# A change to a kernel

A Trainium2 kernel in Tile. Each change is traced through the code before it is run; then its result is given, and at the end why.

## The reference

~~~python
import numpy as np
def setup_inputs():
    batch, seq, dim = 32, 512, 1024
    return {
        "x": np.random.randn(batch, seq, dim).astype(np.float32),
    }
def reference(x: np.ndarray) -> np.ndarray:
    return np.sum(x, axis=-1).astype(np.float32)
import numpy as _np_drawn
_drawn = setup_inputs
def setup_inputs():
    _np_drawn.random.seed(54002051)
    return _drawn()
~~~

## The kernel

This version passes the check below.

~~~python
import concourse.bass as bass
import concourse.tile as tile
from concourse import bass_utils, mybir
F32 = mybir.dt.float32
ADD = mybir.AluOpType.add
COPY = mybir.ActivationFunctionType.Copy
X = mybir.AxisListType.X
BLOCKS = (113, 15)
G = 16
BUFS = 3
ACT_ROWS = 7
CUT = 576
CUTS = (0, 9, 13, 15)
EARLY = 2
def row_sums(nc, x: bass.AP, out: bass.AP):
    P = nc.NUM_PARTITIONS
    x_flat = x.flatten_outer_dims()
    R, D = x_flat.shape
    C = R // P
    assert R % P == 0 and C == sum(BLOCKS)
    out_flat = out.rearrange("a (b c) -> (a b c)", c=1)
    xs, outs = [], []
    r0 = 0
    for n in BLOCKS:
        xs.append(x_flat[r0 : r0 + P * n].rearrange("(p c) d -> p (c d)", p=P))
        outs.append(out_flat[r0 : r0 + P * n].rearrange("(p c) -> p c", p=P))
        r0 += P * n
    def sbuf(name, n):
        return nc.alloc_sbuf_tensor(name, [P, n], F32)
    xt = [sbuf(f"xt{i}", G * D) for i in range(BUFS)]
    lead = sbuf("lead", D)
    tail = sbuf("tail", D + 16)
    pairs = [sbuf(f"pairs{i}", D // 2) for i in range(3)]
    sums = [sbuf(f"res{i}", n) for i, n in enumerate(BLOCKS)]
    x_z, res_z = xs[0], sums[0]
    Z = BLOCKS[0]
    z0 = Z - G
    names = [f"slot{i}" for i in range(BUFS)] + ["first", "piece0", "piece1", "piece2", "tail0"]
    names += ["tail1", "vec", "act", "early_store", "store"]
    sems = {n: nc.alloc_semaphore(n) for n in names}
    slots = [sems[f"slot{i}"] for i in range(BUFS)]
    vec, act = sems["vec"], sems["act"]
    numbers = [s.num for s in sems.values()]
    assert numbers == list(range(numbers[0], numbers[0] + len(numbers)))
    count = {"vec": 0, "act": 0}
    def rows_dve(t, j, n, res, c):
        nc.vector.tensor_reduce(
            out=res[:, c : c + n],
            in_=t[:, j * D : (j + n) * D].rearrange("p (j d) -> p j d", d=D),
            axis=X,
            op=ADD,
        ).then_inc(vec, 1)
        count["vec"] += 1
    def rows_act(t, j, n, res, c):
        for i in range(n):
            v = t[:, (j + i) * D : (j + i + 1) * D]
            nc.scalar.activation(
                out=v, in_=v, func=COPY, accum_out=res[:, c + i : c + i + 1]
            ).then_inc(act, 1)
            count["act"] += 1
    def pairs_dve(t, a, b, acc, pairs):
        h = (a + b) // 2
        nc.vector.tensor_tensor_reduce(
            out=pairs[:, 0 : h - a], in0=t[:, a:h], in1=t[:, h:b], scale=1.0, scalar=0.0,
            op0=ADD, op1=ADD, accum_out=acc,
        ).then_inc(vec, 1)
        count["vec"] += 1
    groups = []
    for k, n in enumerate(BLOCKS):
        c = 1 if k == 0 else 0
        end = z0 if k == 0 else n
        while c < end:
            m = min(G, end - c)
            groups.append((k, c, m))
            c += m
    n_bufs = len(groups)
    freed = {}
    loads = [(0, lead[:, :], xs[0][:, 0:D], sems["first"])]
    for b, (k, c, m) in enumerate(groups):
        loads.append((b, xt[b % BUFS][:, 0 : m * D], xs[k][:, c * D : (c + m) * D], slots[b % BUFS]))
    last = xt[n_bufs % BUFS]
    for k, (i, j) in enumerate(zip(CUTS, CUTS[1:])):
        loads.append((n_bufs, last[:, i * D : j * D], x_z[:, (z0 + i) * D : (z0 + j) * D], sems[f"piece{k}"]))
    for k, (i, j, gap) in enumerate(((0, CUT, 0), (CUT, D, 16))):
        e = (Z - 1) * D
        loads.append((0, tail[:, i + gap : j + gap], x_z[:, e + i : e + j], sems[f"tail{k}"]))
    nc.vector.memset(tail[:, CUT + 15 : CUT + 16], 0.0).then_inc(vec, 1)
    count["vec"] += 1
    nc.vector.wait_ge(sems["first"], 16)
    rows_dve(lead, 0, 1, sums[0], 0)
    for b, (k, c, m) in enumerate(groups):
        a = ACT_ROWS if b == n_bufs - 1 else 0
        nc.vector.wait_ge(slots[b % BUFS], 16 * (b // BUFS + 1))
        rows_dve(xt[b % BUFS], 0, m - a, sums[k], c)
        freed[b] = count["vec"]
        if a:
            nc.scalar.wait_ge(slots[b % BUFS], 16 * (b // BUFS + 1))
            rows_act(xt[b % BUFS], m - a, a, sums[k], c + m - a)
    body_vec, body_act = count["vec"], count["act"]
    for k in range(2):
        i, j = CUTS[k], CUTS[k + 1]
        h = (j - i) // 2
        nc.vector.wait_ge(sems[f"piece{k}"], 16)
        rows_dve(last, i, h, res_z, z0 + i)
        nc.scalar.wait_ge(sems[f"piece{k}"], 16)
        rows_act(last, i + h, j - i - h, res_z, z0 + i + h)
    nc.scalar.wait_ge(sems["piece2"], 16)
    rows_act(last, 14, 1, res_z, z0 + 14)
    nc.vector.wait_ge(sems["piece2"], 16)
    pairs_dve(last, 13 * D, 14 * D, res_z[:, z0 + 13 : z0 + 14], pairs[2])
    nc.vector.wait_ge(sems["tail0"], 16)
    pairs_dve(tail, 0, CUT, tail[:, CUT + 14 : CUT + 15], pairs[0])
    nc.vector.wait_ge(vec, count["vec"])
    nc.vector.engine_nop()
    nc.vector.wait_ge(sems["tail1"], 16)
    pairs_dve(tail, CUT + 14, D + 16, res_z[:, Z - 1 : Z], pairs[1])
    for b, dst, src, s in loads:
        if b >= BUFS:
            nc.sync.wait_ge(vec, freed[b - BUFS])
        nc.sync.dma_start(out=dst, in_=src).then_inc(s, 16)
    nc.sync.wait_ge(sems["piece2"], 16)
    nc.sync.wait_ge(vec, body_vec)
    nc.sync.wait_ge(act, body_act)
    for k, n in enumerate(BLOCKS):
        end = z0 if k == 0 else n
        nc.sync.dma_start(out=outs[k][:, 0:end], in_=sums[k][:, 0:end]).then_inc(sems["early_store"], 16)
    nc.sync.wait_ge(vec, count["vec"])
    nc.sync.wait_ge(act, count["act"])
    nc.sync.dma_start(out=outs[0][:, z0:Z], in_=res_z[:, z0:Z]).then_inc(sems["store"], 16)
    nc.sync.wait_ge(sems["early_store"], 16 * len(BLOCKS))
    nc.sync.sem_clear(range(numbers[0], sems["store"].num))
    nc.sync.wait_ge(sems["store"], 16).then_inc(sems["store"], -16)
def kernel_body(tc: tile.TileContext, x: bass.AP, out: bass.AP):
    tc.close()
    tc.compile()
    nc = tc.nc
    row_sums(nc, x, out)
    sp = mybir.EngineType.SP
    fn = nc.m.functions[0]
    entry, body = None, None
    for blk in fn.blocks:
        ops = [i for i in blk.instructions if i.engine == sp]
        if entry is None:
            entry = blk
        elif any(i.opcode == "DMACopy" for i in ops):
            body = blk
            break
    code = list(body.instructions)
    loads = [i for i in code if i.engine == sp and i.opcode == "DMACopy"][:EARLY]
    for load in loads:
        assert not load.sync_info.on_wait
        code.remove(load)
    body.instructions = code
    code = list(entry.instructions)
    at = next(k for k, i in enumerate(code) if i.engine == sp and i.opcode == "Drain")
    code[at:at] = loads
    entry.instructions = code
_INS = ['x']
_OUTS = [((32, 512), 'float32')]
def kernel(**inputs):
    import numpy as _np
    import concourse.bacc as _bacc
    import concourse.tile as _tile
    from concourse import mybir as _mybir
    from concourse.bass_utils import run_bass_kernel_spmd as _run
    nc = _bacc.Bacc("TRN2", target_bir_lowering=False, num_devices=1)
    arrays, args = {}, []
    for name in _INS:
        a = _np.ascontiguousarray(inputs[name])
        if a.dtype.kind in "iu":
            a = a.astype(_np.int64)
        arrays[f"in_{name}_dram"] = a
        args.append(nc.dram_tensor(f"in_{name}_dram", a.shape, _mybir.dt.from_np(a.dtype), kind="ExternalInput").ap())
    for i, (shape, dtype) in enumerate(_OUTS):
        dt = _mybir.dt.from_np(_np.dtype(dtype))
        args.append(nc.dram_tensor(f"out_{i}_dram", shape, dt, kind="ExternalOutput").ap())
    with _tile.TileContext(nc) as tc:
        kernel_body(tc, *args)
    r = _run(nc, [arrays], core_ids=[0])
    got = tuple(r.results[0][f"out_{i}_dram"] for i in range(len(_OUTS)))
    return got[0]
~~~

## The check

Each version is built for the chip and then run in the instruction-level simulator with its race detector on. The run must end, and the outputs must be finite and agree with the reference within bounds. A version can fail by a data race, a semaphore race, a deadlock, NaN or inf, wrong values, a read of memory that it has not written, or a refusal by the build. The simulator fills memory that was never written with NaN and refuses most reads of bytes that still belong to an earlier tile. Tile gives a tile its slot at its first write; tiles of one tag take their slots in the order in which the code first writes them, while other ready work may be reordered; a deadlock over slots is found when the kernel is built.

## Change 1, to the kernel above

~~~diff
--- before.py
+++ after.py
@@ -12,6 +12,7 @@
 CUT = 576
 CUTS = (0, 9, 13, 15)
 EARLY = 2
+HALF = 64
 def row_sums(nc, x: bass.AP, out: bass.AP):
     P = nc.NUM_PARTITIONS
     x_flat = x.flatten_outer_dims()
@@ -124,12 +125,16 @@
     for k, n in enumerate(BLOCKS):
         end = z0 if k == 0 else n
         nc.sync.dma_start(out=outs[k][:, 0:end], in_=sums[k][:, 0:end]).then_inc(sems["early_store"], 16)
+    nc.sync.wait_ge(act, count["act"])
     nc.sync.wait_ge(vec, count["vec"])
-    nc.sync.wait_ge(act, count["act"])
-    nc.sync.dma_start(out=outs[0][:, z0:Z], in_=res_z[:, z0:Z]).then_inc(sems["store"], 16)
+    nc.sync.dma_start(out=outs[0][0:HALF, z0:Z], in_=res_z[0:HALF, z0:Z]).then_inc(sems["store"], 16)
+    nc.scalar.wait_ge(act, count["act"])
+    nc.scalar.wait_ge(vec, count["vec"]).then_inc(act, 1)
+    nc.scalar.dma_start(out=outs[0][HALF:P, z0:Z], in_=res_z[HALF:P, z0:Z]).then_inc(sems["store"], 16)
+    nc.sync.wait_ge(act, count["act"] + 1)
     nc.sync.wait_ge(sems["early_store"], 16 * len(BLOCKS))
     nc.sync.sem_clear(range(numbers[0], sems["store"].num))
-    nc.sync.wait_ge(sems["store"], 16).then_inc(sems["store"], -16)
+    nc.sync.wait_ge(sems["store"], 32).then_inc(sems["store"], -32)
 def kernel_body(tc: tile.TileContext, x: bass.AP, out: bass.AP):
     tc.close()
     tc.compile()
~~~

### Trace

1. The diff by hunk.
 - Hunk 1 adds `HALF = 64`.
 - Hunk 2 swaps the final `act` and `vec` waits on sync and narrows the sync store to partitions 0 to 63 of `res_z[:, z0:Z]`. It adds two waits on scalar, the second carrying `.then_inc(act, 1)`, and a scalar DMA for partitions 64 to 127. It adds a sync wait for `count["act"] + 1` and changes the `store` wait and decrement from 16 to 32.

2. Counts. Z = 113, G = 16, z0 = 97. Block 0 gives columns 1 to 96 in six groups of 16; block 1 gives one group of 15. So `n_bufs` = 7.
 - `vec`: memset 1, lead 1, groups 7 (`body_vec` = 9), pieces 2, pairs 3, for 14.
 - `act`: 7 in the last group (`body_act` = 7), then 5 for piece 0 (9 - 4), 2 for piece 1 (4 - 2), 1 for piece 2, for 15.
 - The added increment is a Python-side constant outside `count`, so `count["act"]` stays 15 and the new wait asks for 16.

3. Shapes. `outs[0]` is [128, 113]; `outs[0][HALF:P, z0:Z]` is 64 by 16, as is `res_z[HALF:P, z0:Z]`. The halves 0:64 and 64:128 meet without overlap and cover all 128 partitions. The early stores write columns 0 to 96 of block 0 and all of block 1, so no output byte is written twice. Partition enters through dim 0 of the SBUF side. A DMA issued from scalar is HWDGE, with same-dtype plain copy, which the Trainium skill's DMA page allows from ACT.

4. Can the scalar store read `res_z` before it is written? Its columns are written by scalar activations (`accum_out`) and by vector reductions. `nc.scalar.wait_ge(act, count["act"])` needs all 15 activations complete, which matters because program order on one engine is not enough. `nc.scalar.wait_ge(vec, count["vec"])` needs all 14 vector completions. Both stand before the DMA on the issuing sequencer. The sync store has the same two waits in the other order, and both must be met either way.

5. Can the new increment stand in for an activation? The sync wait for 15 could be met falsely if the +1 landed while an activation was outstanding. The +1 rides on a wait that follows scalar's own wait for `act` >= 15, so all 15 have landed first. The value 16 then means exactly 15 activations plus that one. Earlier, `wait_ge(act, body_act)` for 7 also sees only in-order activation increments.

6. Is the clear ordered with scalar's waits? `sem_clear(range(numbers[0], sems["store"].num))` zeroes `vec` and `act`, on which scalar now waits. If sync cleared first, scalar would hang. Sync must first pass `wait_ge(act, 16)`; the sixteenth increment happens only when scalar's `vec` wait has been met, and scalar's `act` wait precedes that. Both new waits are therefore behind scalar when the clear runs, and nothing increments `act` afterwards. The vector waits on `vec`, the slots and the pieces precede the last vector increments, which sync awaits.

7. The `store` semaphore. Two DMAs on two queues each add 16. An intermediate count would not tell which landed, but the only wait asks for 32, the full total of both. `store` is excluded from the half-open clear range, so a scalar store landing after the clear loses nothing. `.then_inc(sems["store"], -32)` returns 32 to 0. The wait-with-update form on scalar matches the form sync already used.

8. Can the engines wait in a circle? Scalar's waits need only activations and vector work; vector needs loads, and every load is issued by sync before sync reaches the end waits. Sync's wait for 16 needs scalar, which needs nothing after sync's early stores. No cycle exists.

9. The block editing in `kernel_body` filters `i.engine == sp`, so the scalar DMA is never among the first two loads. Those are still the `lead` and first slot loads, without waits.

10. Weighing. No step ended in a fault. The riskiest new access is scalar's pair of waits against the clear of `vec` and `act`; `nc.sync.wait_ge(act, count["act"] + 1)` closes it. A smaller uncertainty remains in how the builder treats a wait that carries an increment on scalar. The forecast is that the version passes.

Verdict before the run: it passes the check (chance of passing: 87 in 100).

### Result

The version passed the check. It also gave the right result on a Trainium2 chip.

## Why change 1 passed

A near version failed with a semaphore race:

~~~text
SemaphoreRace: SP (I-163) clears semaphore 109:vec from 14 to 0 and is not ordered after Activation (I-161)'s wait for it >= 14, which this update can make false again: on hardware the wait may pass before that, after it, or never.
~~~

From that version to this one:

~~~diff
--- before.py
+++ after.py
@@ -130,6 +130,7 @@
     nc.sync.dma_start(out=outs[0][0:HALF, z0:Z], in_=res_z[0:HALF, z0:Z]).then_inc(sems["store"], 16)
     nc.scalar.wait_ge(act, count["act"])
-    nc.scalar.wait_ge(vec, count["vec"])
+    nc.scalar.wait_ge(vec, count["vec"]).then_inc(act, 1)
     nc.scalar.dma_start(out=outs[0][HALF:P, z0:Z], in_=res_z[HALF:P, z0:Z]).then_inc(sems["store"], 16)
+    nc.sync.wait_ge(act, count["act"] + 1)
     nc.sync.wait_ge(sems["early_store"], 16 * len(BLOCKS))
     nc.sync.sem_clear(range(numbers[0], sems["store"].num))
~~~

Scalar now waits on `vec` and `act`, which sync later zeroes with `sem_clear(range(numbers[0], sems["store"].num))`; that is where the change could most easily have broken. Sync's own waits prove only that the counts reached 14 and 15, not that scalar has got past its waits.

The line that closes it is `nc.scalar.wait_ge(vec, count["vec"]).then_inc(act, 1)`, paired with `nc.sync.wait_ge(act, count["act"] + 1)`. Activations supply 15 of `act`, so 16 needs the increment carried by scalar's `vec` wait. Scalar's `act` wait comes earlier on the same engine. The clear therefore follows both.

The near version lacks just this increment and this sync wait. Its message names SP (I-163) clearing `vec` from 14 to 0, unordered with Activation (I-161)'s wait for 14: the clear and `nc.scalar.wait_ge(vec, count["vec"])`. The rule comes from the message: a clear that can make a wait false again must be ordered after that wait.

By the message, on hardware that wait may never pass; the near version on a chip is not run. Data is safe too: both stores follow waits for 14 and 15, and `store` lies outside the cleared range and is awaited at 32, the sum of two 16s.

The trace in hindsight. Step 6 decided it: it found the clear of `vec` and `act` and the increment that orders it behind scalar's waits; the near version's message confirms that danger. Recounted, 14 and 15 hold.

Step 8 is false where it says "Scalar's waits need only activations and vector work": scalar also waits for loads, once on a slot and on `piece0`, `piece1` and `piece2`. Its finding of no cycle stands, since sync issues those loads before its end waits.

Step 4 is false where it says that the sync store has the same two waits "in the other order": after the change sync and scalar both wait for `act` first and then for `vec`. Its finding stands, since both waits must be met in either order.

The result settles step 10's doubt about "a wait that carries an increment on scalar": the build, the simulator and a chip run accepted it. No step rested on left-out lines.

To carry over. When a change gives another engine a wait on a semaphore that is later cleared, check that the clearing engine waits for a signal sent after that wait passed, not merely for the same count.
